# A change to a kernel

A Trainium2 kernel in Tile. Each change is traced through the code before it is run; then its result is given, and at the end why.

## The inputs

From the reference program:

~~~python
D_MODEL = 1024
BATCH = 1
SEQ = 1024
DEPTH = 1
D_MIX = D_MODEL
HEAD_DIM = 64
D_ATTN = D_MIX // 2
N_Q_HEADS = D_ATTN // HEAD_DIM
N_KV_HEADS = 2
Q_PER_KV = N_Q_HEADS // N_KV_HEADS
WINDOW = 128
BLOCK = WINDOW
D_SSM = D_MIX - D_ATTN
SSM_GROUP = 16
N_SSM_GROUPS = D_SSM // SSM_GROUP
STATE = 64
D_KV = N_KV_HEADS * HEAD_DIM
D_IN = D_ATTN + 2 * D_KV + D_SSM
D_FF = ((8 * D_MODEL // 3 + 127) // 128) * 128
N_MOD = 9
EPS = 1e-6
kernel_name = "hybrid_swa_sinks_s5_macaron_sandwich_adaln"
~~~

The reference program's inputs, by name, type and shape:

~~~text
x: float32 [1, 1024, 1024]
c: float32 [1, 1024]
w_ada: float32 [1, 1024, 9216]
b_ada: float32 [1, 9216]
g_pre_ff1: float32 [1, 1024]
g_post_ff1: float32 [1, 1024]
w1_gate: float32 [1, 1024, 2816]
w1_up: float32 [1, 1024, 2816]
w1_down: float32 [1, 2816, 1024]
g_pre_mix: float32 [1, 1024]
g_post_mix: float32 [1, 1024]
w_in: float32 [1, 1024, 1280]
attn_sinks: float32 [1, 8]
ssm_a_re: float32 [1, 32, 64]
ssm_a_im: float32 [1, 32, 64]
ssm_log_step: float32 [1, 32]
ssm_b_re: float32 [1, 32, 64, 16]
ssm_b_im: float32 [1, 32, 64, 16]
ssm_c_re: float32 [1, 32, 16, 64]
ssm_c_im: float32 [1, 32, 16, 64]
ssm_d: float32 [1, 512]
ssm_w_glu: float32 [1, 512, 512]
ssm_b_glu: float32 [1, 512]
g_attn_out: float32 [1, 512]
g_ssm_out: float32 [1, 512]
w_out: float32 [1, 1024, 1024]
g_pre_ff2: float32 [1, 1024]
g_post_ff2: float32 [1, 1024]
w2_gate: float32 [1, 1024, 2816]
w2_up: float32 [1, 1024, 2816]
w2_down: float32 [1, 2816, 1024]
~~~

## The kernel

This version passes the check below. Parts that the changes do not touch are left out, as marked.

~~~python
from contextlib import ExitStack
import numpy as np
import concourse.bass as bass
import concourse.tile as tile
from concourse import mybir
from concourse.masks import make_identity
from concourse._compat import with_exitstack
F32 = mybir.dt.float32
F32R = mybir.dt.float32r
I32 = mybir.dt.int32
AF = mybir.ActivationFunctionType
ALU = mybir.AluOpType
MUL, ADD, SUB, MAX, MIN = ALU.mult, ALU.add, ALU.subtract, ALU.max, ALU.min
P = 128
D = 1024
NK = 8
NT = 8
FF = 2816
NF = FF // P
EPS = 1e-6
NH = 8
BIG = 12582912.0
NEG = -1.0e30
@with_exitstack
def tile_layer(ctx: ExitStack, tc: tile.TileContext, a: dict, out: bass.AP, stage: str = "all"):
    nc = tc.nc
    pe, act, dve, pool, sp = nc.tensor, nc.scalar, nc.vector, nc.gpsimd, nc.sync
    cp = ctx.enter_context(tc.tile_pool(name="consts", bufs=1))
    sb = ctx.enter_context(tc.tile_pool(name="slots", bufs=1))
    sm = ctx.enter_context(tc.tile_pool(name="small", bufs=4))
    ps = ctx.enter_context(tc.tile_pool(name="banks", bufs=1, space=bass.MemoryType.PSUM))
    dr = ctx.enter_context(tc.tile_pool(name="dram", bufs=1, space=bass.MemoryType.DRAM))
    uid = [0]
    def slot(tag, shape, dt=F32):
        uid[0] += 1
        return sb.tile([P] + list(shape), dt, tag=tag, name=f"{tag}_{uid[0]}")
    def bank(tag, shape=(512,)):
        uid[0] += 1
        return ps.tile([P] + list(shape), F32, tag=tag, name=f"{tag}_{uid[0]}")
    def small(n, name):
        uid[0] += 1
        return sm.tile([P, n], F32, tag=f"s_{name}_{n}", name=f"s{uid[0]}")
    class Rot:
        def __init__(self, *tags):
            self.tags, self.i = tags, 0
        def __call__(self):
            t = self.tags[self.i % len(self.tags)]
            self.i += 1
            return t
    def names(c, *idx):
        return tuple(f"{c}{i}" for i in idx)
    def split(hi, lo, src):
        act.copy(hi, src)
        dve.tensor_tensor(lo, src, hi.bitcast(F32), op=SUB)
    def mm3(psum, wh, wl, xh, xl, first, last):
        pe.matmul(psum, wh, xh, start=first, stop=False)
        pe.matmul(psum, wh, xl, start=False, stop=False)
        pe.matmul(psum, wl, xh, start=False, stop=last)
    tr_rot = Rot("b6", "b7")
    o_rot = Rot(*names("h", *range(8)))
    ident = cp.tile([P, P], F32, name="ident")
    make_identity(nc, ident)
    ones = cp.tile([P, 2], F32, name="ones")
    pool.memset(ones, 1.0)
    cols = cp.tile([P, 136], F32, name="cols")
    modc = cp.tile([P, 72], F32, name="modc")
    gsc = cp.tile([P, 3, 8], F32, name="gsc")
    ggc = cp.tile([P, 3, 8], F32, name="ggc")
    r8 = cp.tile([P, 16], F32, name="r8")
    rstd_a, rstd_s, ss_a = (cp.tile([P, 8], F32, name=x) for x in ("rstd_a", "rstd_s", "ss_a"))
    sink = cp.tile([P, NH], F32, name="sink")
    crow = slot("c0", [D])
    sp.dma_start(crow, a["c"].partition_broadcast(P))
    act.activation(crow, crow, AF.Silu)
# ... lines 75 to 78 left out
    x_d = [a["x"], dr.tile([NT, P, D], F32, name="x1_d"), dr.tile([NT, P, D], F32, name="x2_d"), out]
    row_d = dr.tile([3, D], F32, name="row_d")
    e_d = dr.tile([4, P, 4, 2, P], F32, name="e_d")
    f_d = dr.tile([4, P, 2, 4, P], F32, name="f_d")
    tw_d = dr.tile([4, P, 2, 512], F32, name="tw_d")
    kp_d = dr.tile([512, 240], F32, name="kp_d")
    g_ds = [dr.tile([NF // 2, 7, P, 512], F32, name=f"g_d{i}") for i in range(2)]
    def rsqrt(v, n):
        s, y = small(n, "rss"), small(n, "rsy")
        act.activation(s, v, AF.Sqrt)
        dve.reciprocal(y, s)
        dve.scalar_tensor_tensor(s, y, -0.5, y, op0=MUL, op1=MUL)
        dve.tensor_tensor(s, s, v, op=MUL)
        dve.scalar_tensor_tensor(y, s, 1.5, y, op0=ADD, op1=MUL)
        return y
    def rstd_of(ss, n, count):
        v = small(n, "rsv")
        dve.tensor_scalar(v, ss, 1.0 / count, EPS, op0=MUL, op1=ADD)
        return rsqrt(v, n)
    def row_rstd(src, junk):
        ss = small(1, "ss")
        act.activation(junk, src, AF.Square, accum_out=ss)
        return rstd_of(ss, 1, D)
    def ada_load(j, tag):
        w = slot(tag, [D])
        sp.dma_start(w, a["w_ada"][j])
        return w
    def ada_block(j, w):
        return dve.tensor_tensor_reduce(w, w, crow, 1.0, b_ada[:, j : j + 1], MUL, ADD, modc[:, j : j + 1])
    def ada_late(j, w):
        pool.tensor_tensor(w, w, crow, op=MUL)
        return lambda: act.activation(w, w, AF.Identity, accum_out=modc[:, j : j + 1])
    def mod(v):
        return modc[:, 8 * v : 8 * v + 8]
    def gate_row(n, v, half):
        g = ggc[:, n, :]
        if half:
            dve.scalar_tensor_tensor(g, mod(v), 0.5, gains[:, 2 * n + 1, :], op0=MUL, op1=MUL)
        else:
            dve.tensor_tensor(g, mod(v), gains[:, 2 * n + 1, :], op=MUL)
        pool.dma_start(row_d[n].rearrange("(k p) -> p k", p=P), g)
    def scale_cols(n, v, ks=slice(0, 8)):
        dve.scalar_tensor_tensor(gsc[:, n, ks], mod(v)[:, ks], 1.0, gains[:, 2 * n, ks], op0=ADD, op1=MUL)
    def load_row(n, tag):
        r = slot(tag, [D])
        sp.dma_start(r, row_d[n].partition_broadcast(P))
        return r
    def turned(xs, b):
        pt = bank(tr_rot(), [4, P])
        for kk in range(4):
            k = 4 * b + kk
            pe.transpose(pt[:, kk, :], xs[:, k * P : (k + 1) * P], ident)
        return pt
    def to_hf(t, xs, hf, *ns):
        for b, n in enumerate(ns):
            pt = turned(xs, b)
            for kk in range(4):
                k = 4 * b + kk
                dst = hf[k][:, t * P : (t + 1) * P]
                if n is None and b == 0:
                    act.copy(dst, pt[:, kk, :])
                elif n is None:
                    dve.tensor_copy(dst, pt[:, kk, :])
                elif b == 0:
                    act.activation(
                        dst, pt[:, kk, :], AF.Identity, scale=gsc[:, n, k : k + 1], bias=mod(3 * n)[:, k : k + 1]
                    )
                else:
                    dve.tensor_scalar(
                        dst, pt[:, kk, :], gsc[:, n, k : k + 1], mod(3 * n)[:, k : k + 1], op0=MUL, op1=ADD
                    )
    def by_j(x, c, n):
        return x.rearrange("p (j c) -> p j c", j=8)[:, :, c : c + n]
    def to_mix(t, xs, stage, b, i):
        pt = turned(xs, b)
        for kk in range(4):
            k = 4 * b + kk
            dst, src = by_j(stage[k], 16 * i, 16), pt[:, kk, :].rearrange("p (j l) -> p j l", j=8)
            scale, shift = gsc[:, 1, k : k + 1], mod(3)[:, k : k + 1]
            if b == 0:
                act.activation(dst, src, AF.Identity, scale=scale, bias=shift)
            else:
                dve.tensor_scalar(dst, src, scale, shift, op0=MUL, op1=ADD)
    def split_mix(ts, stage, hm, ks):
        for k in ks:
            split(*(by_j(x[k], 16 * ts[0], 16 * len(ts)) for x in hm), by_j(stage[k], 0, 16 * len(ts)))
    def epilogue(n, t, f, grow, x_tag, j_tag, g_tag, normed, eng=dve):
        xt, junk, g = slot(x_tag, [D]), slot(j_tag, [D]), slot(g_tag, [D])
        sp.dma_start(xt, x_d[n][t])
        r = row_rstd(f, junk)
        eng.tensor_tensor(g, f, grow, op=MUL)
        dve.scalar_tensor_tensor(xt, g, r[:, 0:1], xt, op0=MUL, op1=ADD)
        sp.dma_start(x_d[n + 1][t], xt)
        if normed:
            r = row_rstd(xt, f)
            act.activation(f, xt, AF.Identity, scale=r[:, 0:1])
    def epilogue_half(n, t, f, grow, x_tag, j_tag, g_tag, normed):
        xt, junk, g = slot(x_tag, [D]), slot(j_tag, [D]), slot(g_tag, [D])
        sp.dma_start(xt, x_d[n][t])
        halves = slice(0, 512), slice(512, D)
        ss = small(2, "ssh")
        lo, hi = halves
        act.activation(junk[:, hi], f[:, hi], AF.Square, accum_out=ss[:, 1:2])
        pool.tensor_tensor(g[:, hi], f[:, hi], grow[:, hi], op=MUL)
        dve.tensor_scalar(ss[:, 1:2], ss[:, 1:2], 1.0 / D, EPS, op0=MUL, op1=ADD)
        def finish():
            act.activation(junk[:, lo], f[:, lo], AF.Square, accum_out=ss[:, 0:1])
            dve.tensor_tensor(g[:, lo], f[:, lo], grow[:, lo], op=MUL)
            v = small(1, "ssv")
            dve.scalar_tensor_tensor(v, ss[:, 0:1], 1.0 / D, ss[:, 1:2], op0=MUL, op1=ADD)
            r = rsqrt(v, 1)
            if normed:
                dve.scalar_tensor_tensor(xt, g, r[:, 0:1], xt, op0=MUL, op1=ADD)
                sp.dma_start(x_d[n + 1][t], xt)
                r = row_rstd(xt, f)
                act.activation(f, xt, AF.Identity, scale=r[:, 0:1])
            else:
                for h, eng in zip(halves, (sp, act)):
                    dve.scalar_tensor_tensor(xt[:, h], g[:, h], r[:, 0:1], xt[:, h], op0=MUL, op1=ADD)
                    eng.dma_start(x_d[n + 1][t][:, h], xt[:, h])
        return finish
    class Weights:
        ORDER = ("1", "6", "2", "5", "7", "3", "4")
        def __init__(self, w, first_tags):
            self.w = w
            self.first_tags = first_tags
            self.seq = [(u, m) for u in range(2, NF) for m in self.ORDER]
            self.raw, self.state, self.ops, self.n = {}, {}, {}, 0
            self.r_rot = Rot(*names("r", 0, 1, 2, 3))
            self.w_rot = Rot(*names("w", 0, 1, 2, 3))
            self.t_rot = Rot("t0", "t1")
        def load(self, u, c):
            if u >= NF or (u, c) in self.raw:
                return
            r = slot(self.r_rot(), [2, 512])
            sp.dma_start(r, self.w[u // 2, u % 2, c])
            self.raw[u, c] = r
            self.state.setdefault(u, {})
        def first(self, c):
            for u in range(2):
                self.load(u, c)
                for f in range(2):
                    op = slot(self.w_rot() if c == 0 else self.first_tags[2 * u + f], [2, 512], F32R)
                    split(op[:, 0], op[:, 1], self.raw[u, c][:, f])
                    self.ops[u, f, c] = op
        def conv(self, upto):
            while self.n < min(upto, len(self.seq)):
                u, m = self.seq[self.n]
                for i in range(2):
                    self.load(u, i)
                r0, r1, st = self.raw[u, 0], self.raw[u, 1], self.state[u]
                b11, b12, b21, b22 = r0[:, 0], r0[:, 1], r1[:, 0], r1[:, 1]
                if m == "6":
                    dve.tensor_tensor(b11, b12, b11, op=SUB)
                    st["t2"] = slot(self.t_rot(), [512])
                    dve.tensor_tensor(st["t2"], b22, b11, op=SUB)
                if m == "7":
                    dve.tensor_tensor(b12, b22, b12, op=SUB)
                if m == "4":
                    dve.tensor_tensor(st["t2"], b21, st["t2"], op=SUB)
                src = {"1": b11, "6": st.get("t2"), "2": b21, "5": b11, "7": b12, "3": b22, "4": st.get("t2")}[m]
                op = slot(self.w_rot(), [2, 512], F32R)
                split(op[:, 0], op[:, 1], src)
                self.ops[u, m] = op
                self.n += 1
                if m == "4":
                    for i in range(2):
                        self.load(u + 2, i)
    A_OF = {"1": "a11", "2": "a12", "3": "s4", "4": "a22", "5": "s1", "6": "s2", "7": "s3"}
    class GateUp:
        def __init__(self, n, wt, hf, slots, eng):
            self.g_d, self.wt, self.hf, self.slots, self.eng = g_ds[n // 2], wt, hf, slots, eng
            self.pb_rot = Rot(*names("b", 0, 1, 2, 3, 4, 5))
            self.A, self.pb, self.st = {}, {}, {}
        def q(self, r, c, k):
            return self.hf[4 * c + k][:, 512 * r : 512 * r + 512]
        def put(self, name, k, src):
            o = slot(self.slots[name][k], [2, 512], F32R)
            split(o[:, 0], o[:, 1], src)
            self.A.setdefault(name, []).append(o)
        def block(self, r, c, k):
            self.put(f"a{r + 1}{c + 1}", k, self.q(r, c, k))
        def s12(self):
            q = self.q
            for k in range(4):
                dve.tensor_tensor(q(1, 1, k), q(1, 0, k), q(1, 1, k), op=ADD)
                self.put("s1", k, q(1, 1, k))
                pool.tensor_tensor(q(1, 0, k), q(0, 0, k), q(1, 0, k), op=SUB)
            for k in range(4):
                dve.tensor_tensor(q(1, 1, k), q(1, 1, k), q(0, 0, k), op=SUB)
                self.put("s2", k, q(1, 1, k))
                pool.tensor_tensor(q(0, 1, k), q(0, 1, k), q(1, 1, k), op=SUB)
        def s34(self):
            for k in range(4):
                self.put("s3", k, self.q(1, 0, k))
            for k in range(4):
                self.put("s4", k, self.q(0, 1, k))
        def first(self, r, c, between=None):
            for k in range(4):
                x = self.A[f"a{r + 1}{c + 1}"][k]
                for u in range(2):
                    for f in range(2):
                        if c == 0 and k == 0:
                            self.pb[r, u, f] = bank(f"b{4 * r + 2 * u + f}")
                        w = self.wt.ops[u, f, c][:, :, k * P : (k + 1) * P]
                        mm3(self.pb[r, u, f], w[:, 0], w[:, 1], x[:, 0], x[:, 1], c == 0 and k == 0, c == 1 and k == 3)
                if between:
                    between(k)
        def first_done(self, r):
            for f in range(2):
                s = slot(o_rot(), [512])
                act.activation(s, self.pb[r, 0, f], AF.Silu)
                dve.tensor_tensor(s, s, self.pb[r, 1, f], op=MUL)
                self.result(0, r, f, s)
            if r == 1:
                self.sums(0, [slot(o_rot(), [512]) for _ in range(4)])
        def result(self, pair, r, f, s):
            self.st[r, f] = s
            if (r, f) != (1, 0):
                sp.dma_start(self.g_d[pair, {(0, 0): 0, (0, 1): 1, (1, 1): 3}[r, f]], s)
        def sums(self, pair, dst):
            a11, a12, a21, a22 = (self.st[i] for i in ((0, 0), (0, 1), (1, 0), (1, 1)))
            s1, s2, s3, s4 = dst
            for m, d, x, y, op in ((7, s3, a11, a21, SUB), (5, s1, a21, a22, ADD), (6, s2, s1, a11, SUB), (3, s4, a12, s2, SUB)):
                self.eng.tensor_tensor(d, x, y, op=op)
                sp.dma_start(self.g_d[pair, m - 1], d)
        def rest(self, hook):
            U = {}
            wt = self.wt
            def step(u, m):
                op, x = wt.ops.pop((u, m)), self.A[A_OF[m]]
                st = U.setdefault(u, {})
                pb = bank(self.pb_rot())
                for k in range(4):
                    wk = op[:, :, k * P : (k + 1) * P]
                    mm3(pb, wk[:, 0], wk[:, 1], x[k][:, 0], x[k][:, 1], k == 0, k == 3)
                def done(r, f, src):
                    if u % 2 == 0:
                        act.activation(src, src, AF.Silu)
                        st[r, f] = src
                    else:
                        s = U[u - 1][r, f]
                        dve.tensor_tensor(s, s, src, op=MUL)
                        self.result(u // 2, r, f, s)
                def new(key):
                    st[key] = slot(o_rot(), [512])
                    return st[key]
                def add(dst, x):
                    dve.tensor_tensor(dst, x, pb, op=ADD)
                    return dst
# ... lines 329 to 350 left out
    NH_F = NF // 2
    PRODUCTS = ("1", "2", "5", "6", "3", "7")
    def down(n, wd, then, hook, last):
        g_d = g_ds[n // 2]
        ns = len(PRODUCTS) * NH_F
        L, R, raw, ops, late_ops, last_raw, last_ops = {}, {}, {}, {}, {}, {}, {}
# ... lines 357 to 362 left out
        def upto(key, n_, most, f):
            while state[key] < min(n_, most):
                f(state[key])
                state[key] += 1
        def load(s):
            m, i = PRODUCTS[s // NH_F], s % NH_F
            g = slot(raw_rots[0 if s < 4 else 1 if m != "7" else 2](), [512])
            sp.dma_start(g, g_d[i, int(m) - 1])
            raw[s] = g
            if m in "12":
                if m == "1":
                    L[i] = slot(f"a{i}", [2, 512])
                tc.keep_in_program_order(sp.dma_start(L[i][:, int(m) - 1], wd[i, int(m) - 1, :, 0]))
            elif m in "56":
                if m == "5":
                    R[i] = slot(f"a{16 + i}", [2, 512])
                tc.keep_in_program_order(sp.dma_start(R[i][:, int(m) - 5], wd[i, int(m) - 5, :, 1]))
        def sums(s):
            m, i = PRODUCTS[s // NH_F], s % NH_F
            if m == "5":
                pool.tensor_tensor(L[i][:, 0], R[i][:, 0], L[i][:, 0], op=SUB)
            elif m == "6":
                pool.tensor_tensor(L[i][:, 0], R[i][:, 1], L[i][:, 0], op=SUB)
            elif m == "3":
                pool.tensor_tensor(L[i][:, 1], L[i][:, 1], L[i][:, 0], op=SUB)
            elif m == "7":
                pool.tensor_tensor(R[i][:, 0], R[i][:, 1], R[i][:, 0], op=SUB)
        def conv(s):
            m, i = PRODUCTS[s // NH_F], s % NH_F
            upto("load", s + 1, ns, load)
            upto("sum", s + 3, min(ns, state["load"]), sums)
            src = {"1": L[i][:, 0], "2": L[i][:, 1], "5": L[i][:, 0], "6": L[i][:, 0]}.get(m)
            if src is None:
                src = R[i][:, "73".index(m)]
            g = raw.pop(s)
            x, w = slot(a_rot(), [2, 512], F32R), slot(w_rot(), [2, 512], F32R)
            split(x[:, 0], x[:, 1], g)
            split(w[:, 0], w[:, 1], src)
            ops[s] = (x, w)
            upto("load", s + 7 if s > 3 else s + 5, ns, load)
        def last_load(s):
            t, c, nc_ = pieces[s]
            g = slot(piece_rot(), [nc_, P])
            sp.dma_start(g, g_d[c : c + nc_, 3, :, t * P : (t + 1) * P].rearrange("i p t -> p i t"))
            last_raw[s] = g
        def last_conv(s):
            upto("lload", s + 1, len(pieces), last_load)
            g = last_raw.pop(s)
            x = slot(last_rot(), [2, pieces[s][2], P], F32R)
            split(x[:, 0], x[:, 1], g)
            last_ops[s] = x
            upto("lload", s + 3, len(pieces), last_load)
        f = [None] * NT
        lo, hi = slice(0, 512), slice(512, D)
# ... lines 417 to 462 left out
        for s, (t, c, nc_) in enumerate(pieces):
            upto("lconv", s + 3, len(pieces), last_conv)
            x = last_ops.pop(s)
            if c == 0:
                pb = bank(pb_rot())
                y = f[4 + t]
                tags = (f"q{t % 2}", "w3" if t < 2 else "q2", ("r0", "r2", "r3", "q3")[t])
                finish = epilogue_half(n, 4 + t, y, grow, *tags, then is not None)
            for i in range(nc_):
                w = late_ops[c + i]
                mm3(pb, x[:, 0, i], x[:, 1, i], w[:, 0], w[:, 1], c + i == 0, c + i == NH_F - 1)
            if c + nc_ == NH_F:
                dve.tensor_tensor(y[:, lo], y[:, lo], pb, op=ADD)
                finish()
                if then is not None:
                    todo.extend(then(f, 4 + t))
            if todo:
                todo.pop(0)()
# ... lines 481 to 483 left out
    AT = (1, 1, 0, 1, 0, 1, 0, 1, 0, 1, 0, 1)
    mb = Rot(*names("b", *range(8)))
    class Stream:
        def __init__(self, items, r_rot, ahead):
            self.items, self.r_rot, self.ahead = items, r_rot, ahead
            self.raw, self.ready, self.i = {}, {}, 0
        def load(self, upto):
            while self.i < min(upto, len(self.items)):
                ap, shape = self.items[self.i][:2]
                r = slot(self.r_rot(), shape)
                sp.dma_start(r, ap)
                self.raw[self.i] = r
                self.i += 1
        def conv(self, i):
            if i >= len(self.items) or i in self.ready:
                return
            self.load(i + 1)
            ap, shape, th, tl, *gain = self.items[i]
            hi, lo = slot(th, shape, F32R), slot(tl, shape, F32R)
            r = self.raw.pop(i)
            if gain:
                act.activation(hi, r, AF.Identity, scale=gain[0])
                dve.scalar_tensor_tensor(lo, r, gain[0], hi.bitcast(F32), op0=MUL, op1=SUB)
            else:
                split(hi, lo, r)
            self.ready[i] = (hi, lo)
            self.load(i + 1 + self.ahead)
        def get(self, i):
            self.conv(i)
            return self.ready.pop(i)
    QKV = (0, 2, 1, 3, 4, 5)
    def mix_streams():
        sets = [("w2", "w3"), ("w0", "w1"), ("q4", "q3"), ("q0", "q1"), ("q2", "q5"), ("q6", "q7")]
        ins = [(a["w_qkv"][i], [NK, P], *sets[j]) for j, i in enumerate(QKV)]
        us = [(a["w_u"][i], [2, 512], f"q{2 * i}", f"q{2 * i + 1}") for i in range(4)]
        outs = [("a24", "a25"), ("a26", "a27"), ("w0", "w1"), ("w2", "w3")]
        outs2 = outs[:2] + [("a0", "a1"), ("a2", "a3")]
        late = [(a["w_out"][i], [D], *outs[i], g_attn[:, i : i + 1]) for i in range(4)]
        late += [(a["w_glu"][i], [4, P], f"h{4 + 2 * (i % 2)}", f"h{5 + 2 * (i % 2)}") for i in range(4)]
        shares = [(a["w_out"][4 + i], [D], *outs2[i], g_ssm[:, i : i + 1]) for i in range(4)]
        return Stream(ins, Rot(*names("r", 2, 3, 0, 1)), 3), Stream(us, Rot("w2", "w3"), 1), Stream(late, Rot("a14", "a15", "a14", "a15", "r0", "c0", "r0", "c0"), 1), Stream(shares, Rot(*names("w", 0, 1, 2, 3)), 3)
    def mix(hm, st, st_u, late, shares, todo, start):
        def hk(k, lo):
            return hm[lo][k]
        kT, vT = slot("a16", [D]), slot("a17", [D])
        qT = [slot(f"a{18 + m}", [D]) for m in range(4)]
        v_hi, v_lo = slot("a22", [NT, P], F32R), slot("a23", [NT, P], F32R)
        dsts = [kT, vT] + qT
        wq = {}
        def project(i, hf):
            wh, wl = wq[i]
            pb = bank(mb(), [8, 64])
            for k in range(NK):
                xh, xl = (hk(k, lo).rearrange("p (j c) -> p j c", j=8)[:, :, 64 * hf : 64 * hf + 64] for lo in range(2))
                mm3(pb, wh[:, k, :], wl[:, k, :], xh, xl, k == 0, k == NK - 1)
            blocks = dsts[i][:, 512 * hf : 512 * hf + 512].rearrange("p (t j l) -> p t j l", t=4, j=8)
            act.mul(blocks, pb.rearrange("p j (t l) -> p t j l", t=4), 0.125 if i >= 2 else 1.0)
            if i == 1:
                pt = bank(mb(), [4, P])
                for k in range(4):
                    t = 4 * hf + k
                    pe.transpose(pt[:, k, :], vT[:, t * P : (t + 1) * P], ident)
                split(v_hi[:, 4 * hf : 4 * hf + 4, :], v_lo[:, 4 * hf : 4 * hf + 4, :], pt)
        for j, i in enumerate(QKV):
            wq[i] = st.get(j)
            st.conv(j + 1)
            project(i, 0)
            if todo and j < 2:
                for f in todo[: 4 if j == 0 else None]:
                    f()
                todo = todo[4:]
# ... lines 555 to 560 left out
        A = {}
        def at_scores(t):
            nk = 1 if t == 0 else 2
            p2 = [slot(x, [2, 2, 256]) for x in (("a26", "a27"), ("a17", "c0"))[t % 2]]
            pr = {4 * kv + m: p2[m // 2][:, kv, m % 2] for kv in range(2) for m in range(4)}
            mx = small(8, "mx")
            ks = slice((2 - nk) * P, 256)
            for mp in range(2):
                pb = [bank(mb(), [2, 256]) for _ in range(2)]
                for m in (2 * mp, 2 * mp + 1):
                    for kv in range(2):
                        rows = slice(64 * kv, 64 * kv + 64)
                        pe.matmul(
                            pb[kv][:, m % 2, ks],
                            qT[m][rows, t * P : (t + 1) * P],
                            kT[rows, (t + 1 - nk) * P : (t + 1) * P],
                            start=True,
                            stop=True,
                        )
# ... lines 580 to 597 left out
        def at_turn(t):
            nk = 1 if t == 0 else 2
            pr = A.pop(t)
            A[t] = {}
            for kv in range(2):
                for b in range(2 - nk, 2):
                    pt = bank(mb(), [4, P])
                    for m in range(4):
                        pe.transpose(pt[:, m, :], pr[4 * kv + m][:, b * P : (b + 1) * P], ident)
                    A[t][kv, b] = ph, pl = slot(o_rot(), [512], F32R), slot(o_rot(), [512], F32R)
                    split(ph, pl, pt.rearrange("p m q -> p (m q)"))
# ... lines 609 to 627 left out
        def ss_load(q):
            e = slot(f"q{q % 2}", [4, 2, P])
            tw = slot(f"q{2 + q % 2}", [2, 512])
            f = slot(f"q{4 + q % 2}", [2, 4, P])
            tt = slot(f"q{6 + q % 2}", [8, P])
            sp.dma_start(e, e_d[q])
            sp.dma_start(tw, tw_d[q])
            for j in range(8):
                src = kp_d[q * P : (q + 1) * P, 112 - 16 * j : 240 - 16 * j].rearrange("(g h) w -> h g w", g=8)
                sp.dma_start(tt[16 * j : 16 * j + 16], src)
            sp.dma_start(f, f_d[q])
            B[q] = dict(e=e, tw=tw, f=f, t=tt)
        def at(n):
            if 3 <= n < NT + 3:
                at_values(n - 3)
            if 2 <= n < NT + 2:
                at_turn(n - 2)
            if n < NT:
                at_scores(n)
        wu, un = [], []
        def project_u(j):
            pb = bank(mb())
            for k in range(NK):
                hh, hl = (hk(k, lo)[:, j * P : (j + 1) * P] for lo in range(2))
                wh, wl = (w[:, k % 2, :] for w in wu[k // 2])
                pe.matmul(pb, hh, wh, start=k == 0, stop=False)
                pe.matmul(pb, hh, wl, start=False, stop=False)
                pe.matmul(pb, hl, wh, start=False, stop=k == NK - 1)
            for q in range(4):
                act.copy(un[q][:, :, j, :], pb[:, q * P : (q + 1) * P].rearrange("p (g h) -> p g h", g=8))
# ... lines 658 to 673 left out
        B = {}
# ... lines 675 to 689 left out
        W = [slot(t, [2, 512]) for t in names("a", 4, 5, 6)]
# ... lines 691 to 714 left out
            def v3(x):
                return x.rearrange("p (g c) -> p g c", g=4)[:, :, 0 : P - 1]
# ... lines 717 to 745 left out
        def y_split(q):
            y_hl[q] = tuple(slot(t, [D], F32R) for t in names("q", *((0, 2), (4, 6), (1, 3), (5, 7))[q]))
            split(*y_hl[q], y_t[q])
        acc = []
        def out_a(t):
            acc.append(slot(("r1", "r2", "r3", "a14", "a15", "a4", "a5", "a6")[t], [D]))
            tk = slice(t * P, (t + 1) * P)
            for dh in range(2):
                dk = slice(dh * 512, dh * 512 + 512)
                pb = bank(mb())
                for m in range(4):
                    mm3(pb, mix_a[0][m][:, tk], mix_a[1][m][:, tk], wo[m][0][:, dk], wo[m][1][:, dk], m == 0, m == 3)
                dve.tensor_scalar(acc[t][:, dk], pb, rstd_a[:, t : t + 1], None, op0=MUL)
        wo, mix_a = [], []
        def more(n):
            if n < NT + 3:
                at(n)
            if n == NT + 2:
                late.load(1)
                dve.tensor_copy(rstd_a, rstd_of(ss_a, 8, 512))
                mix_a.extend([slot(f"a{16 + 4 * i + m}", [D], F32R) for m in range(4)] for i in range(2))
                for m in range(4):
                    split(mix_a[0][m], mix_a[1][m], ag[m])
                wo.extend(late.get(i) for i in range(4))
            return n + 1
        ss_load(1)
# ... lines 772 to 782 left out
        ss_load(3)
        while n < NT + 3:
            n = more(n)
        ss_state(3)
# ... lines 787 to 789 left out
        y_split(0)
        y_split(1)
        out_a(2)
        out_a(3)
        ss_out(3)
        for t in range(4, 8):
            out_a(t)
        y_split(2)
        y_split(3)
        shares.load(4)
        late.conv(4)
        late.conv(5)
        if stage == "ypre":
            for q in range(4):
                sp.dma_start(out[q], y_t[q])
            return None
        mix_s = [[slot(f"a{16 + 2 * m + i}", [D], F32R) for i in range(2)] for m in range(4)]
        sqs = slot("a7", [D])
        y_rot, s_rot = Rot("t0", "t1", "h0", "h1"), Rot("h2", "h3")
        for m in range(4):
            gh, gl = late.get(4 + m)
            for hf in range(2):
                tk = slice(hf * 512, hf * 512 + 512)
                pb = bank(mb())
                for k in range(4):
                    mm3(pb, gh[:, k, :], gl[:, k, :], y_hl[k][0][:, tk], y_hl[k][1][:, tk], k == 0, k == 3)
                y2 = slot(y_rot(), [512])
                act.activation(y2, pb, AF.Sigmoid, bias=b_glu[:, m : m + 1])
                dve.tensor_tensor(y2, y2, y_t[m][:, tk], op=MUL)
                split(mix_s[m][0][:, tk], mix_s[m][1][:, tk], y2)
                if m == 0:
                    act.activation(sqs[:, tk], y2, AF.Square)
                else:
                    s2 = slot(s_rot(), [512])
                    act.activation(s2, y2, AF.Square)
                    pool.tensor_tensor(sqs[:, tk], sqs[:, tk], s2, op=ADD)
            if m < 2:
                late.conv(6 + m)
            shares.conv(m)
        wo = [shares.get(i) for i in range(4)]
        grow = load_row(1, "a12")
        hf = [slot(f"q{k}", [D]) for k in range(NK)]
        g2 = start(hf)
        wt = g2.wt
        x_rot = Rot("a10", "a11")
        def turn(t):
            to_hf(t, acc[t], hf, 2, 2)
        for t in range(NT):
            tk = slice(t * P, (t + 1) * P)
            pbs = [bank(f"b{(2 * t + dh) % 6}") for dh in range(2)]
            for dh, pb in enumerate(pbs):
                dk = slice(dh * 512, dh * 512 + 512)
                for m in range(4):
                    mm3(pb, mix_s[m][0][:, tk], mix_s[m][1][:, tk], wo[m][0][:, dk], wo[m][1][:, dk], m == 0, m == 3)
            if t == 0:
                pc = bank(tr_rot(), [8])
                for i in range(NT):
                    pe.matmul(pc[:, i : i + 1], sqs[:, i * P : (i + 1) * P], ones[:, 0:1], start=True, stop=True)
                dve.tensor_copy(rstd_s, rstd_of(pc, 8, 512))
            for dh, pb in enumerate(pbs):
                dk = slice(dh * 512, dh * 512 + 512)
                dve.scalar_tensor_tensor(acc[t][:, dk], pb, rstd_s[:, t : t + 1], acc[t][:, dk], op0=MUL, op1=ADD)
            epilogue(1, t, acc[t], grow, x_rot(), "a13", ("c0", "a8")[t % 2], True, pool)
            if t >= 3:
                turn(t - 3)
            if t == 3:
                for u in range(2):
                    wt.load(u, 0)
            if t == 5:
                for u in range(2):
                    wt.load(u, 1)
                wt.first(0)
            if t >= 6:
                for k in range(3) if t == 6 else (3,):
                    g2.block(0, 0, k)
        if stage == "mix":
            return None
        g2.first(0, 0, lambda k: turn({0: 5, 2: 6}[k]) if k % 2 == 0 else None)
        for k in range(4):
            g2.block(0, 1, k)
        wt.first(1)
        g2.first(0, 1, lambda k: turn(7) if k == 1 else None)
        for k in range(4):
            g2.block(1, 0, k)
        g2.first(1, 0)
        for k in range(4):
            g2.block(1, 1, k)
        return g2
    def prep_steps():
        spr = ctx.enter_context(tc.tile_pool(name="ssm", bufs=1))
        V = {}
        def T(name, shape=(16,)):
            if name not in V:
                V[name] = spr.tile([P] + list(shape), F32, name=name)
            return V[name]
# ... lines 885 to 995 left out
        def cmul(dr_, di_, ar, ai, br, bi, tm, neg):
            pool.tensor_tensor(dr_, ar, br, op=MUL)
            pool.tensor_tensor(tm, ai, bi, op=MUL)
            pool.tensor_tensor(dr_, dr_, tm, op=SUB)
            pool.tensor_tensor(di_, ar, bi, op=MUL)
            pool.tensor_tensor(tm, ai, br, op=MUL)
            pool.tensor_tensor(di_, di_, tm, op=ADD)
            if neg:
                dve.tensor_scalar(di_, di_, -1.0, None, op0=MUL)
        def step_e(q):
            gs = slice(4 * q, 4 * q + 4)
            G = {}
            def compute():
                G["g"] = gr, gi = [slot(t, [4, 8, 16]) for t in ("q3", "q4")]
                tm = slot("q5", [4, 8, 16])
                sh = [P, 4, 8, 16]
                rv, bb = V["rv"], V["bb"]
                pr, pi = (rv[:, i, gs, :].unsqueeze(3).broadcast_to(sh) for i in range(2))
                br, bi = (bb[:, i, gs, :].unsqueeze(2).broadcast_to(sh) for i in range(2))
                cmul(gr, gi, pr, pi, br, bi, tm, False)
            def products():
                et = slot("c0", [4, 2, P])
                for ri, g in enumerate(G["g"]):
                    pt = bank(tr_rot(), [4, P])
                    for k in range(4):
                        pe.transpose(pt[:, k, :], g[:, k].rearrange("p j h -> p (j h)"), ident)
                    act.copy(et[:, :, ri, :], pt)
                pool.dma_start(e_d[q], et)
            return compute, products
        def step_f(q):
            gs = slice(4 * q, 4 * q + 4)
            G = {}
            def compute():
# ... lines 1029 to 1037 left out
                if q == 0:
                    pool.memset(bd, 0.0)
                    z = slot("c0", [4, 112])
                    pool.memset(z, 0.0)
                    pool.dma_start(kp_d.rearrange("(p g) w -> p g w", g=4)[:, :, 0:112], z)
                for gp in range(2):
                    pool.tensor_copy(bd[64 * gp : 64 * gp + 64, :, :, gp, :], bb[64 * gp : 64 * gp + 64, :, gs, :])
                for ri, f in enumerate((fr, fi)):
                    pool.dma_start(f_d[q, :, ri].rearrange("p g (k h) -> p g k h", k=8), f[:, :, 1:9, :])
            def products():
                bd = V["bd"]
                pk = bank(tr_rot(), [P])
                for g in range(4):
                    for ri, f in enumerate(G["f"]):
                        pe.matmul(
                            pk[32 * g : 32 * g + 32, :],
                            bd[:, ri, g].rearrange("p a h -> p (a h)"),
# ... lines 1055 to 1057 left out
                        )
                ks = slot("c0", [P])
                act.copy(ks, pk)
                dve.scalar_tensor_tensor(ks[:, 0:16], V["delta"], d_col[:, q : q + 1], ks[:, 0:16], op0=MUL, op1=ADD)
                pool.dma_start(kp_d[q * P : (q + 1) * P, 112:240], ks)
            return compute, products
        def step_tw(q):
            gs = slice(4 * q, 4 * q + 4)
            sh = [P, 4, P]
            ang, n, t = (slot(x, [4, P]) for x in ("q3", "q4", "q5"))
# ... lines 1068 to 1074 left out
                if i == 0:
                    dve.tensor_tensor(ang, ang, t, op=ADD)
            dve.scalar_tensor_tensor(n, ang, -1.0, ang, op0=MUL, op1=MIN)
            tw = slot("c0", [2, 4, P])
            act.activation(tw[:, 0], n, AF.Sin, bias=V["hpi"][:, 0:1], scale=6.283185)
            act.activation(tw[:, 1], ang, AF.Sin, scale=6.283185)
            pool.dma_start(tw_d[q], tw.rearrange("p r g c -> p r (g c)"))
        def two(f, q):
            f(q)
            f(q + 1)
        steps = [step_base, lambda: two(step_tw, 0), lambda: two(step_tw, 2)]
        parts = [f(q) for q in range(4) for f in (step_e, step_f)]
        steps.append(parts[0][0])
        for i in range(1, 8):
            steps.append(lambda i=i: (parts[i - 1][1](), parts[i][0]()))
        steps.append(parts[7][1])
        return steps
    hf = [slot(f"q{k}", [D]) for k in range(NK)]
    w1 = Weights(a["w1_gu"], names("a", 4, 5, 6, 7))
    g1 = GateUp(0, w1, hf, {
        "a11": names("a", 16, 17, 18, 19), "a12": names("a", 20, 21, 22, 23), "s1": names("a", 24, 25, 26, 27),
        "s2": names("a", 0, 1, 2, 3), "s3": names("a", 4, 5, 6, 7), "a21": names("a", 8, 9, 10, 11),
        "s4": names("a", 8, 9, 10, 11), "a22": names("a", 12, 13, 14, 15)}, dve)
    ada_rot = Rot(*names("a", 8, 9, 10, 11, 12, 13, 14, 15, 20, 21, 22, 23, 12, 13, 14, 15))
    def load_in_order(tag, src, shape=(D,)):
        w = slot(tag, shape)
        tc.keep_in_program_order(sp.dma_start(w, src))
        return w
    def x_in(xi, junk):
        r = row_rstd(xi, slot(junk, [D]))
        act.activation(xi, xi, AF.Identity, scale=r[:, 0:1])
        return xi
    def ada_in(k, ws):
        ada_block(8 + k, ws[0])
        ada_late(k, ws[1])()
        dve.tensor_tensor(modc[:, k : k + 1], modc[:, k : k + 1], b_ada[:, k : k + 1], op=ADD)
        scale_cols(0, 1, slice(k, k + 1))
    def modulate(r, k):
        x = g1.q(r, k // 4, k % 4)
        dve.tensor_scalar(x, x, gsc[:, 0, k : k + 1], mod(0)[:, k : k + 1], op0=MUL, op1=ADD)
    def loads(c):
        xs = [load_in_order(f"a{4 * c + t}", x_d[0][4 * c + t]) for t in range(4)]
        ada = []
        for k in range(4 * c, 4 * c + 4):
            if k % 4 == 3:
                for u in range(2):
                    w1.load(u, c)
            ada.append([load_in_order(ada_rot(), a["w_ada"][j]) for j in (8 + k, k)])
        return xs, ada
    xs, ada = loads(0)
    for t in range(4):
        with tc.high_priority():
            to_hf(t, x_in(xs[t], f"a{24 + t}"), hf, None, None)
    for k in range(4):
        ada_in(k, ada[k])
        modulate(0, k)
        g1.block(0, 0, k)
    w1.first(0)
    g1.first(0, 0)
    xs, ada = loads(1)
    for t in range(4):
        to_hf(4 + t, x_in(xs[t], f"a{24 + t}"), hf, 0, None)
    for k in range(4):
        g1.block(1, 0, k)
    g1.first(1, 0)
    for k in range(4, 8):
        ada_in(k, ada[k - 4])
        for r in range(2):
            modulate(r, k)
            g1.block(r, 1, k - 4)
    w1.first(1)
    g1.first(0, 1)
    sp.dma_start(sink, a["sinks"].partition_broadcast(P))
    def second_half(g):
        for i in range(2):
            g.wt.load(2, i)
        g.first_done(0)
        g.wt.conv(3)
        g.s12()
        g.first(1, 1)
        g.first_done(1)
        g.s34()
# ... lines 1157 to 1160 left out
    def hook1(i):
        if i >= 4 and i % 3 and (ada_rest or ada_raw or ada_open):
# ... lines 1163 to 1169 left out
            if ada_raw:
                j, w = ada_raw.pop(0)
                if i % 3 == 1:
                    ada_open.append(ada_late(j, w))
                    by_pool.append(j)
                else:
                    tc.keep_in_program_order(ada_block(j, w))
            if not (ada_raw or ada_open):
                for j in by_pool:
                    dve.tensor_tensor(modc[:, j : j + 1], modc[:, j : j + 1], b_ada[:, j : j + 1], op=ADD)
                gate_row(0, 2, True)
                scale_cols(1, 4)
                gate_row(1, 5, False)
                scale_cols(2, 7)
                gate_row(2, 8, True)
                prep.extend(prep_steps())
        elif prep and i % 5 == 3:
            prep.pop(0)()
    def hook2(i):
        while prep and (i % 2 or i == NH_F - 1):
            prep.pop(0)()
            if i < NH_F - 1:
                break
    g1.rest(hook1)
    ins, us, late, shares = mix_streams()
    hm = [[], []]
    stages = {}
    def to_mix_(f, t):
        if t == 0:
            for lo in range(2):
                hm[lo].extend(slot(f"a{8 * lo + k}", [D], F32R) for k in range(NK))
        ts = [t for t in {0: (0, 1, 2, 3), 4: (4, 5), 5: (4, 5)}.get(t, (t,))]
        stage = stages.setdefault(ts[0], [])
        def steps(t, b):
            if not stage and len(ts) > 1:
                stage.extend(slot(f"h{k}", [P * len(ts)]) for k in range(NK))
            elif not stage:
                for i in range(2):
                    x = slot(f"t{i}" if t == 6 else f"h{i}", [4, P])
                    stage.extend(x[:, k] for k in range(4))
            to_mix(t, f[t], stage, b, t - ts[0])
        todo = [lambda t=t, b=b: steps(t, b) for t in (ts if t == 0 else [t]) for b in range(2)]
        if t != 4:
            todo += [lambda ks=ks: split_mix(ts, stage, hm, ks) for ks in (range(0, 4), range(4, 8))]
        return todo
    def before_mix():
        ins.load(3)
        ins.conv(0)
    def dump(n):
        for t in range(NT):
            xt = slot("q0", [D])
            sp.dma_start(xt, x_d[n][t])
            sp.dma_start(out[t], xt)
    todo = down(0, a["w1_d"], to_mix_, hook2, before_mix)
    if stage == "ffn1":
        return dump(1)
    def start(hf):
        return GateUp(2, Weights(a["w2_gu"], names("a", 16, 17, 18, 19)), hf, {
            "a11": names("a", 7, 9, 14, 15), "a12": names("a", 20, 21, 22, 23), "a21": names("a", 24, 25, 26, 27),
            "s4": names("a", 24, 25, 26, 27), "a22": names("a", 10, 11, 12, 13), "s1": names("a", 8, 4, 5, 6),
            "s2": names("a", 0, 1, 2, 3), "s3": names("a", 16, 17, 18, 19)}, pool)
    g2 = mix(hm, ins, us, late, shares, todo, start)
    if stage in ("u", "ypre"):
        return
    if stage == "mix":
        return dump(2)
    second_half(g2)
    g2.rest(lambda i: None)
    down(2, a["w2_d"], None, lambda i: None, lambda: None)
def _cols(v, n):
    return np.asarray(v, dtype=np.float32).reshape(n, P).T
def layout(i):
    g = {k: np.asarray(v) for k, v in i.items()}
    c = np.ascontiguousarray
    o = {}
    o["x"] = c(g["x"][0].reshape(NT, 16, 8, D).transpose(0, 2, 1, 3).reshape(NT, P, D))
    o["c"] = c(g["c"][0])
    o["w_ada"] = c(g["w_ada"][0].T.reshape(72, P, D))
# ... lines 1248 to 1260 left out
    o["w_u"] = c(w[:, 768:].reshape(4, 2, P, 512).transpose(0, 2, 1, 3))
    wo = g["w_out"][0]
    o["w_out"] = c(np.concatenate([wo[:512][heads], wo[512:]]).reshape(8, P, D))
    o["w_glu"] = c(g["ssm_w_glu"][0].reshape(4, P, 4, P).transpose(2, 1, 0, 3))
    o["sinks"] = c(g["attn_sinks"][0])
    def states(v):
        return v.reshape((16, P) + v.shape[2:]).swapaxes(0, 1)
# ... lines 1268 to 1272 left out
    o["k_delta"] = c(np.tile(np.eye(16, dtype=np.float32), (8, 1)))
# ... lines 1274 to 1280 left out
def unlayout(y):
    return np.ascontiguousarray(y.reshape(NT, 8, 16, D).transpose(0, 2, 1, 3)).reshape(1, NT * P, D)
_OUT = (NT, P, D)
def kernel(**inputs):
# ... lines 1285 to 1288 left out
    for name, v in layout(inputs).items():
        arrays[f"in_{name}"] = v
        aps[name] = nc.dram_tensor(f"in_{name}", v.shape, mybir.dt.from_np(v.dtype), kind="ExternalInput").ap()
    out = nc.dram_tensor("out_x", _OUT, F32, kind="ExternalOutput").ap()
# ... lines 1293 to 1297 left out
~~~

## The check

Each version is built for the chip and then run in the instruction-level simulator with its race detector on. The run must end, and the outputs must be finite and agree with the reference within bounds. A version can fail by a data race, a semaphore race, a deadlock, NaN or inf, wrong values, a read of memory that it has not written, or a refusal by the build. The simulator fills memory that was never written with NaN and refuses most reads of bytes that still belong to an earlier tile. Tile gives a tile its slot at its first write; tiles of one tag take their slots in the order in which the code first writes them, while other ready work may be reordered; a deadlock over slots is found when the kernel is built. The race detector takes semaphore waits and drains, with what follows from them, as order. Queue order serves between TensorE's matmuls and transposes, except in the row-tile case below; on another engine it does not order a compute instruction's write after an earlier compute instruction's read, whatever the distance. It also counts as data races, when nothing orders them, two engines on one PSUM bank and 32-partition quadrant, reads included; two matmuls from different row tiles of one tiling mode into one bank and quadrant; and two Pool instructions in which different Q7 cores both read or both write the same 16 partitions, the cores being counted from each operand's start partition. A wait on an engine's compute instruction covers its earlier compute instructions. Most reads of SBUF or PSUM bytes last written under another tensor's name are refused, padding included.

## Change 1, to the kernel above

~~~diff
--- before.py
+++ after.py
@@ -49,9 +49,9 @@
             return t
     def names(c, *idx):
         return tuple(f"{c}{i}" for i in idx)
-    def split(hi, lo, src):
+    def split(hi, lo, src, eng=dve):
         act.copy(hi, src)
-        dve.tensor_tensor(lo, src, hi.bitcast(F32), op=SUB)
+        eng.tensor_tensor(lo, src, hi.bitcast(F32), op=SUB)
     def mm3(psum, wh, wl, xh, xl, first, last):
         pe.matmul(psum, wh, xh, start=first, stop=False)
         pe.matmul(psum, wh, xl, start=False, stop=False)
@@ -199,9 +199,8 @@
         return finish
     class Weights:
         ORDER = ("1", "6", "2", "5", "7", "3", "4")
-        def __init__(self, w, first_tags):
-            self.w = w
-            self.first_tags = first_tags
+        def __init__(self, w, first_tags, eng):
+            self.w, self.first_tags, self.eng = w, first_tags, eng
             self.seq = [(u, m) for u in range(2, NF) for m in self.ORDER]
             self.raw, self.state, self.ops, self.n = {}, {}, {}, 0
             self.r_rot = Rot(*names("r", 0, 1, 2, 3))
@@ -219,7 +218,7 @@
                 self.load(u, c)
                 for f in range(2):
                     op = slot(self.w_rot() if c == 0 else self.first_tags[2 * u + f], [2, 512], F32R)
-                    split(op[:, 0], op[:, 1], self.raw[u, c][:, f])
+                    split(op[:, 0], op[:, 1], self.raw[u, c][:, f], self.eng if c == 0 else dve)
                     self.ops[u, f, c] = op
         def conv(self, upto):
             while self.n < min(upto, len(self.seq)):
@@ -254,7 +253,7 @@
             return self.hf[4 * c + k][:, 512 * r : 512 * r + 512]
         def put(self, name, k, src):
             o = slot(self.slots[name][k], [2, 512], F32R)
-            split(o[:, 0], o[:, 1], src)
+            split(o[:, 0], o[:, 1], src, self.eng if name == "a12" and k % 2 else dve)
             self.A.setdefault(name, []).append(o)
         def block(self, r, c, k):
             self.put(f"a{r + 1}{c + 1}", k, self.q(r, c, k))
@@ -519,7 +518,7 @@
         outs = [("a24", "a25"), ("a26", "a27"), ("w0", "w1"), ("w2", "w3")]
         outs2 = outs[:2] + [("a0", "a1"), ("a2", "a3")]
         late = [(a["w_out"][i], [D], *outs[i], g_attn[:, i : i + 1]) for i in range(4)]
-        late += [(a["w_glu"][i], [4, P], f"h{4 + 2 * (i % 2)}", f"h{5 + 2 * (i % 2)}") for i in range(4)]
+        late += [(a["w_glu"][i], [4, P], f"h{2 * i}", f"h{2 * i + 1}") for i in range(4)]
         shares = [(a["w_out"][4 + i], [D], *outs2[i], g_ssm[:, i : i + 1]) for i in range(4)]
         return Stream(ins, Rot(*names("r", 2, 3, 0, 1)), 3), Stream(us, Rot("w2", "w3"), 1), Stream(late, Rot("a14", "a15", "a14", "a15", "r0", "c0", "r0", "c0"), 1), Stream(shares, Rot(*names("w", 0, 1, 2, 3)), 3)
     def mix(hm, st, st_u, late, shares, todo, start):
@@ -805,11 +804,14 @@
             return None
         mix_s = [[slot(f"a{16 + 2 * m + i}", [D], F32R) for i in range(2)] for m in range(4)]
         sqs = slot("a7", [D])
-        y_rot, s_rot = Rot("t0", "t1", "h0", "h1"), Rot("h2", "h3")
-        for m in range(4):
-            gh, gl = late.get(4 + m)
-            for hf in range(2):
-                tk = slice(hf * 512, hf * 512 + 512)
+        y_rot = Rot("t0", "t1")
+        glu, wo = [], []
+        def gate(hf):
+            tk = slice(hf * 512, hf * 512 + 512)
+            for m in range(4):
+                if hf == 0:
+                    glu.append(late.get(4 + m))
+                gh, gl = glu[m]
                 pb = bank(mb())
                 for k in range(4):
                     mm3(pb, gh[:, k, :], gl[:, k, :], y_hl[k][0][:, tk], y_hl[k][1][:, tk], k == 0, k == 3)
@@ -820,44 +822,49 @@
                 if m == 0:
                     act.activation(sqs[:, tk], y2, AF.Square)
                 else:
-                    s2 = slot(s_rot(), [512])
+                    s2 = slot("a8", [512])
                     act.activation(s2, y2, AF.Square)
                     pool.tensor_tensor(sqs[:, tk], sqs[:, tk], s2, op=ADD)
-            if m < 2:
-                late.conv(6 + m)
-            shares.conv(m)
-        wo = [shares.get(i) for i in range(4)]
-        grow = load_row(1, "a12")
+                if hf == 0:
+                    if m < 2:
+                        late.conv(6 + m)
+                    shares.conv(m)
+        def share(t):
+            tk = slice(t * P, (t + 1) * P)
+            pbs = [bank(f"b{(2 * t + dh) % 6}") for dh in range(2)]
+            for m in range(4):
+                for dh, pb in enumerate(pbs):
+                    dk = slice(dh * 512, dh * 512 + 512)
+                    mm3(pb, mix_s[m][0][:, tk], mix_s[m][1][:, tk], wo[m][0][:, dk], wo[m][1][:, dk], m == 0, m == 3)
+            if t % 4 == 0:
+                pc = bank(tr_rot(), [4])
+                for i in range(4):
+                    pe.matmul(pc[:, i : i + 1], sqs[:, (t + i) * P : (t + i + 1) * P], ones[:, 0:1], start=True, stop=True)
+                dve.tensor_copy(rstd_s[:, t : t + 4], rstd_of(pc, 4, 512))
+            for dh, pb in enumerate(pbs):
+                dk = slice(dh * 512, dh * 512 + 512)
+                dve.scalar_tensor_tensor(acc[t][:, dk], pb, rstd_s[:, t : t + 1], acc[t][:, dk], op0=MUL, op1=ADD)
+            tags = (f"w{t % 2}", "w2", ("c0", "w3")[t % 2]) if t < 4 else (f"a{10 + t % 2}", "a13", ("c0", "a8")[t % 2])
+            epilogue(1, t, acc[t], grow, *tags, True, pool)
+        def turn(t):
+            to_hf(t, acc[t], hf, 2, 2)
+        gate(0)
+        wo.extend(shares.get(i) for i in range(4))
+        grow = load_row(1, "a9")
+        for t in range(4):
+            share(t)
+        gate(1)
         hf = [slot(f"q{k}", [D]) for k in range(NK)]
         g2 = start(hf)
         wt = g2.wt
-        x_rot = Rot("a10", "a11")
-        def turn(t):
-            to_hf(t, acc[t], hf, 2, 2)
-        for t in range(NT):
-            tk = slice(t * P, (t + 1) * P)
-            pbs = [bank(f"b{(2 * t + dh) % 6}") for dh in range(2)]
-            for dh, pb in enumerate(pbs):
-                dk = slice(dh * 512, dh * 512 + 512)
-                for m in range(4):
-                    mm3(pb, mix_s[m][0][:, tk], mix_s[m][1][:, tk], wo[m][0][:, dk], wo[m][1][:, dk], m == 0, m == 3)
-            if t == 0:
-                pc = bank(tr_rot(), [8])
-                for i in range(NT):
-                    pe.matmul(pc[:, i : i + 1], sqs[:, i * P : (i + 1) * P], ones[:, 0:1], start=True, stop=True)
-                dve.tensor_copy(rstd_s, rstd_of(pc, 8, 512))
-            for dh, pb in enumerate(pbs):
-                dk = slice(dh * 512, dh * 512 + 512)
-                dve.scalar_tensor_tensor(acc[t][:, dk], pb, rstd_s[:, t : t + 1], acc[t][:, dk], op0=MUL, op1=ADD)
-            epilogue(1, t, acc[t], grow, x_rot(), "a13", ("c0", "a8")[t % 2], True, pool)
-            if t >= 3:
-                turn(t - 3)
-            if t == 3:
+        for t in range(4, NT):
+            share(t)
+            if t < 6:
+                turn(2 * t - 8)
+                turn(2 * t - 7)
                 for u in range(2):
-                    wt.load(u, 0)
+                    wt.load(u, t - 4)
             if t == 5:
-                for u in range(2):
-                    wt.load(u, 1)
                 wt.first(0)
             if t >= 6:
                 for k in range(3) if t == 6 else (3,):
@@ -1090,7 +1097,7 @@
         steps.append(parts[7][1])
         return steps
     hf = [slot(f"q{k}", [D]) for k in range(NK)]
-    w1 = Weights(a["w1_gu"], names("a", 4, 5, 6, 7))
+    w1 = Weights(a["w1_gu"], names("a", 4, 5, 6, 7), dve)
     g1 = GateUp(0, w1, hf, {
         "a11": names("a", 16, 17, 18, 19), "a12": names("a", 20, 21, 22, 23), "s1": names("a", 24, 25, 26, 27),
         "s2": names("a", 0, 1, 2, 3), "s3": names("a", 4, 5, 6, 7), "a21": names("a", 8, 9, 10, 11),
@@ -1224,7 +1231,7 @@
     if stage == "ffn1":
         return dump(1)
     def start(hf):
-        return GateUp(2, Weights(a["w2_gu"], names("a", 16, 17, 18, 19)), hf, {
+        return GateUp(2, Weights(a["w2_gu"], names("a", 16, 17, 18, 19), pool), hf, {
             "a11": names("a", 7, 9, 14, 15), "a12": names("a", 20, 21, 22, 23), "a21": names("a", 24, 25, 26, 27),
             "s4": names("a", 24, 25, 26, 27), "a22": names("a", 10, 11, 12, 13), "s1": names("a", 8, 4, 5, 6),
             "s2": names("a", 0, 1, 2, 3), "s3": names("a", 16, 17, 18, 19)}, pool)
~~~

### Trace

1. Hunks in order.
 - `split` gains `eng=dve` for the subtraction.
 - `Weights` gains `eng`. `Weights.first` uses it for `c == 0`, with operands on tags w0 to w3.
 - `GateUp.put` uses `self.eng` for odd k of "a12".
 - The `w_glu` operands move from h4–h7 reused to pairs h0/h1, h2/h3, h4/h5, h6/h7.
 - The tail of `mix` is rebuilt as `gate(hf)`, `share(t)` and `turn(t)`. `s2` goes to a8, `grow` to a9, and epilogue tags for t < 4 to w0/w1, w2 and c0/w3. `pc` becomes `[4]`, computed at t = 0 and t = 4. The turns move to `turn(2 * t - 8)` and `turn(2 * t - 7)`.
 - `w1` gets `dve`; the second `Weights` gets `pool`.

2. `eng.tensor_tensor(lo, src, hi.bitcast(F32), op=SUB)` on Pool: is each operand in a memory Pool can reach? In `Weights.first` the source is `self.raw[u, c][:, f]`, a `slot` tile. In `put` it is `self.q(...)`, a slice of `hf`, also a `slot` tile. Both outputs are `slot` tiles too. The Trainium skill's PSUM page bars GpSimd from PSUM, and no PSUM operand appears. All operands span 128 partitions from 0, so core k stays on its own 16. The writer of `hi` is ScalarE, and Tile orders that dependency. For `g1`, `self.eng` is dve, so nothing moves there.

3. GLU weights on h0–h7. `late.conv(4)` and `late.conv(5)` now write h0–h3 right after the y splits. Can an older h0–h3 tile still be needed? The old code wrote h0–h3 through `y_rot` and `s_rot` inside the GLU loop, and no printed line between the two places reads an older h tile. In `gate(0)`, m = 0 issues `late.conv(6)` on h4/h5, m = 1 issues `late.conv(7)` on h6/h7, and m = 2, 3 take them. `glu` keeps all four for `gate(1)`. The next o_rot use is in `first_done`, after `gate(1)`. This closes.

4. `gate(0)` and `gate(1)` on `mix_s` and `sqs`. `gate(0)` writes columns 0:512 of each; `share(0)` to `share(3)` read columns 0:512. `gate(1)` writes 512:1024 and `share(4)` to `share(7)` read those. At t = 0, `pc` reads `sqs` blocks 0–3 and fills `rstd_s[:, 0:4]`; at t = 4 it reads blocks 4–7 and fills `rstd_s[:, 4:8]`. Each scalar column is written before its use.

5. Names in closures. `glu, wo = [], []` rebinds `wo` in `mix`, while `out_a` and `more` read the same name. Their last calls, `out_a(7)` and `more`, come earlier in the code. `turn` reads `hf` of `mix`, which is assigned before the first `turn` call; `gate(hf)` has its own parameter. No stale name is met.

6. Tags that must survive `gate(1)`. `s2` on a8 and `grow` on a9 are written while `y_t` is still to be read by `gate(1)`. The tags of `y_t` are in left-out lines, so whether a8 or a9 holds one is not shown. The printed epilogues for t < 4 avoid a10–a13 and use w0–w3, whose `shares` raw tiles are consumed by `shares.conv(3)` in `gate(0)`. Nothing printed places `y_t` on a8 or a9, so no finding is taken from this.

7. `grow` on a9 against `GateUp` slots `"a11": names("a", 7, 9, 14, 15)`. At t = 6 the loop runs `g2.block(0, 0, 1)`, whose operand is on a9. `grow` is still read by `epilogue(1, 7, ...)` one trip later. Is that a cycle? The a9 operand's first write waits for the release of `grow`, hence for the Pool product of epilogue 7. That product needs `acc[7]`, `grow` and a g slot on a8, last held by epilogue 5. `share(7)` matmuls need `mix_s` and `wo`. The other slots of epilogue 7, a11 and a13, were last held by epilogues 5 and 6. None of these needs the a9 operand. Other ready work may be moved ahead of the blocked copy, so it is a delay and no cycle in the printed dependencies; a doubt remains only over how far the scheduler reorders.

8. Raw weights on r0–r3. `acc[0..2]` sit on r1, r2, r3. At t = 4, `turn(0)` and `turn(1)` run, then `wt.load(u, 0)` takes r0 and r1; at t = 5, `turn(2)` and `turn(3)` run, then `wt.load(u, 1)` takes r2 and r3. The last reads of `acc[0]`, `acc[1]`, `acc[2]` come before. `wt.first(0)` takes w0–w3 at t = 5, after the epilogues of t < 4 are written in the code.

9. Who writes each 128-column block of the new `hf`? The turns run by hand:
 - t = 4: `turn(0)`, `turn(1)`.
 - t = 5: `turn(2)`, `turn(3)`.
 - t = 6 and t = 7: the guard `if t < 6` shuts, so no turn.
 - after the loop, unchanged: `turn({0: 5, 2: 6}[k])` at k = 0 and 2 gives 5 and 6, then `turn(7) if k == 1`.

 The set is 0, 1, 2, 3, 5, 6, 7. The old loop ran `turn(t - 3)` for t = 3 to 7, giving 0 to 4. Is `turn(4)` called elsewhere? `share` calls none. The old-to-new line shift is +7 at the end of this hunk and +7 at the next, so no changed line lies between. `turn(4)` is gone.

10. What reads block 4? `to_hf` writes `hf[k][:, t * P : (t + 1) * P]`, so columns 512:640 of all eight `hf` tiles have no writer. `g2.block(1, 0, k)` passes `self.q(1, 0, k)`, which is `hf[k][:, 512:1024]`, to `split`; `act.copy(hi, src)` then reads those columns. The q tags last held the `y_hl` tiles, `[D]` wide under other names, so the bytes still belong to an earlier tile. The read happens on every schedule. `block(0, 0, k)` and `block(0, 1, k)` read only columns 0:512 and are sound.

11. Could something else be met first? The loss of `turn(4)` removes a reader of `acc[4]` on a15, which only frees a15 sooner for `g2.block(0, 0, 3)`. The sole earlier candidate is a build-time deadlock over a9 (step 7) or over the unseen `y_t` tags (step 6), and neither forms a cycle in printed lines.

12. Ranking. The unwritten columns 512:640 are certain on every schedule; the a9 order is only a possible slot problem. The forecast is a refused read in `g2.block(1, 0, 0)`, of bytes that the `hf` tile never wrote.

Verdict before the run: it reads memory that it has not written, or goes out of bounds (chance of passing: 3 in 100).

### Result

The version read memory that it had not written, or went out of bounds.

~~~text
RuntimeError: Attempt to read data for sbuf tensor q0_1637_9268 (id: 1285) accessed memory that's potentially conflicting with
  - q0_1495_8569 (line 36, id: 1176)
~~~

## Trying a fix

Steps 9 and 10 found it: `q0_1637_9268` fits the new `hf[0]`, and `q0_1495_8569`, likely a `y_hl` tile, owns the unwritten columns. The repair must supply `turn(4)` after `share(4)` and before `g2.block(0, 0, 3)`, which takes a15 from `acc[4]`; trip t = 6 satisfies both.

~~~diff
--- before.py
+++ after.py
@@ -867,4 +867,6 @@
             if t == 5:
                 wt.first(0)
+            if t == 6:
+                turn(4)
             if t >= 6:
                 for k in range(3) if t == 6 else (3,):
~~~

The turns become 0 to 7, each once, so every column of all eight `hf` tiles is written before `g2.block(1, 0, k)` reads it. `turn(4)` adds the last reads of `acc[4]` ahead of the a15 operand, and takes b6 and b7 in the usual rotation. The failing version already built, which speaks against a deadlock over a9. A race or wrong value that the refused read hid remains the main risk, and a small one. Chance of passing: 90 in 100.

The patched version passed the check.

The pass confirms that the missing `turn(4)` was the fault; the patch cures it, gives up no part of the change, and was not run on a chip. One must is too strong: "before `g2.block(0, 0, 3)`". The a15 operand's first write waits for the last use of `acc[4]`, so code order alone does not require that place. `grow` shows it: epilogue 7 reads it after the a9 operand's block in the code.

## Why change 1 failed

The check's own rule decides: most reads of SBUF or PSUM bytes last written under another tensor's name are refused, and the read by `act.copy(hi, src)` is one of them. The old loop's `turn(t - 3)` reached index 4 at t = 7, before `g2.block(1, 0, k)`, and so protected the read. On a chip (not run) the code alone shows harm: tokens 512 to 639 would enter the second feed-forward layer as leftover bytes, giving wrong values.

The trace in hindsight. Steps 9 and 10 decided it, and the runs bear them out: the set of turns lacks 4, and `g2.block(1, 0, k)` reads the columns that this leaves unwritten.

Step 6 rested on left-out lines for `y_t`, and step 7 left open how far the scheduler reorders. The patched version keeps a8, a9 and the pairing of `grow` with the a9 operand, so neither place deadlocks or fails this check.

To carry over. When a loop that calls a producer per index is regrouped into several per trip, list every index produced, inside the loop and in later callbacks, and compare the list with the columns the consumers read.
